# A change to a kernel

A Trainium2 kernel in raw Bass. Each change is traced through the code before it is run; then its result is given, and at the end why.

## The inputs

From the reference program:

~~~python
D_MODEL = 1024
BATCH = 1
SEQ = 512
DEPTH = 2
HEAD_DIM = 64
ROPE_DIM = HEAD_DIM // 4
ROPE_THETA = 500000.0
NORM_EPS = 1e-6
Q_BLOCK = 128
D_FF = 4 * D_MODEL
A_HEADS = 8
A_NOPE = HEAD_DIM - ROPE_DIM
A_KV_RANK = 256
IDX_HEADS = 8
IDX_DIM = 64
TOPK_MAX = 256
B_HEADS = 8
C_HEADS = 16
C_KV_GROUPS = 2
C_HPG = C_HEADS // C_KV_GROUPS
CMP_LEN = 32
CMP_STRIDE = 16
CMP_HIDDEN = 2 * HEAD_DIM
SEL_LEN = 64
SEL_N_MAX = 16
WINDOW = 512
N_BRANCH = 3
FORCE_SCORE = 1e4
AB_WIDTHS = (A_HEADS * HEAD_DIM, A_KV_RANK, ROPE_DIM, IDX_HEADS * IDX_DIM, IDX_DIM, IDX_HEADS,
             B_HEADS * HEAD_DIM, B_HEADS * HEAD_DIM, B_HEADS * HEAD_DIM, B_HEADS)
AB_IN = sum(AB_WIDTHS)
C_WIDTHS = (C_HEADS * HEAD_DIM,) + (C_KV_GROUPS * HEAD_DIM,) * 6 + (C_HEADS * N_BRANCH,)
C_IN = sum(C_WIDTHS)
MIX_WIDTH_AB = (A_HEADS + B_HEADS) * HEAD_DIM
MIX_WIDTH_C = C_HEADS * HEAD_DIM
N_EVEN = (DEPTH + 1) // 2
N_ODD = DEPTH // 2
DEPTH_2 = 1
CHUNK = 64
DA_HEADS = 4
DA_HEAD_DIM = 64
def setup_inputs(seed=0):
    out = dict(first_inputs(seed))
    for name, value in second_inputs(seed + 1).items():
        if name != "x":
            out[name + "_2"] = value
    return out
def setup_inputs(seed=0):
    import zlib
    import numpy as np
    out = dict(_drawn_inputs(seed))
    spreads = {}
    factors = {'a_kv_norm': 5.487,
     'a_kidx_norm': 2.954,
     'c_pe_k': 25.96,
     'c_pe_v': 5.017,
     'qn_g_2': 8.0,
     'kn_g_2': 5.425,
     'lam_q1_2': 5.761,
     'lam_k1_2': 5.164,
     'lam_q2_2': 10.753,
     'lam_k2_2': 2.804,
     'subln_g_2': 15.058,
     'sb_out_g_2': 13.511,
     'b_router_g_2': 21.704,
     'b_router_e_2': 23.264,
     'g_ffn_2': 5.74}
    for name, (base, spread) in spreads.items():
        noise = np.random.default_rng([zlib.crc32(name.encode()), seed]).standard_normal(out[name].shape)
        drawn = base * np.exp(spread * noise) if base else spread * noise
        out[name] = __import__('jax').numpy.asarray(drawn.astype(out[name].dtype))
    for name, factor in factors.items():
        out[name] = (out[name] * factor).astype(out[name].dtype)
    return out
~~~

## The kernel

This version passes the check below. Parts that the changes do not touch are left out, as marked.

~~~python
from contextlib import ExitStack
import numpy as np
import concourse.bass as bass
from concourse import mybir
from concourse.alu_op_type import AluOpType as ALU
F32 = mybir.dt.float32
I32 = mybir.dt.int32
U32 = mybir.dt.uint32
ACT = mybir.ActivationFunctionType
AX = mybir.AxisListType
P = 128
T = 512
D = 1024
KT = D // P
NB = T // P
D_FF = 4096
FT = D_FF // P
EPS = 1e-6
NEG = -1e30
TAKEN = -3e38
RING = 8
HD = 64
SCALE = HD ** -0.5
ROPE = 16
TOPK = 128
N_CMP, CMP_LEN, CMP_STRIDE = 31, 32, 16
NE, NG, EPG = 32, 4, 8
EH = 512
CAP = 128
BUCKETS = 32
LV = 640
LAMBDA_INIT = 0.8 - 0.6
N_AB, N_C, N_2, N_O = 24, 16, 24, 8
CH_AB = 0
CH_ABO = CH_AB + N_AB
CH_M0 = CH_ABO + N_O
CH_C = CH_M0 + 2 * FT
CH_CO = CH_C + N_C
CH_M1 = CH_CO + N_O
CH_2 = CH_M1 + 2 * FT
CH_2O = CH_2 + N_2
N_CH = CH_2O + N_O
def shape_constants():
    p = np.arange(P)
    f = np.float32
    c = {}
    c["ident"] = np.eye(P)
    c["ones"] = np.ones((P, P))
    c["pair_ones"] = (p[:, None] // HD == p[None, :] // HD)
# ... lines 50 to 81 left out
    ok = (n[None, None, :] < N_CMP) & (n[None, None, :] * CMP_STRIDE + CMP_LEN - 1 <= t)
    ok = np.repeat(ok[:, :, None, :], 2, axis=2)
    c["cmp_add"] = np.where(ok, 0.0, NEG).reshape(P, -1)
    c["cmp_one"] = ok.reshape(P, -1)
    rel = np.arange(LV) - (T - 1)
    half, exact = BUCKETS // 2, BUCKETS // 4
    m = np.abs(rel)
    mf = np.maximum(m, 1).astype(f)
    large = exact + (np.log(mf / f(exact)) / f(np.log(128 / exact)) * f(half - exact)).astype(np.int32)
    bucket = np.where(rel > 0, half, 0) + np.where(m < exact, m, np.minimum(large, half - 1))
    oh = np.zeros((P, LV))
    oh[bucket, np.arange(LV)] = 1.0
    c["buckets"] = oh
    c["iota"] = np.broadcast_to(np.arange(T), (P, T))
    c["rev8"] = np.broadcast_to(8.0 - np.arange(8), (P, 8))
    c["token"] = np.arange(NB)[None, :] * P + p[:, None]
    c["slot"] = p[:, None]
    return {n: np.ascontiguousarray(a, dtype=f) for n, a in c.items()}
class Packed:
    def __init__(self, parts):
        self.at, w = {}, 0
        for name, a in parts.items():
            self.at[name] = (w, a.shape[1])
            w += a.shape[1]
        self.width = w
        self.array = np.concatenate(list(parts.values()), axis=1)
    def view(self, ap, name):
        o, w = self.at[name]
        return ap[:, o:o + w]
def chunks(w):
    k, n = w.shape
    a = w.reshape(k // D, KT, P, n // P, P)
    return a.transpose(3, 0, 2, 1, 4).reshape(-1, P, KT * P)
def columns(w, cols):
    out = np.zeros((w.shape[0], len(cols)), w.dtype)
    cols = np.asarray(cols)
    out[:, cols >= 0] = w[:, cols[cols >= 0]]
    return out
# ... lines 120 to 175 left out
class Engine:
    def __init__(self, eng, sem):
        self.eng, self.sem, self.n = eng, sem, 0
    def done(self, ins):
        ins.then_inc(self.sem, 1)
        self.n += 1
        return self.sem, self.n
    def wait(self, *ticks):
        for t in ticks:
            if t is not None:
                self.eng.wait_ge(*t)
class Landing:
    def __init__(self, ap, sem):
        self.ap, self.sem = ap, sem
    def load(self, by, src, *released, dst=None):
        by.wait(*released)
        by.eng.dma_start(self.ap if dst is None else dst, src).then_inc(self.sem, 16)
    def wait(self, reader):
        reader.eng.wait_ge(self.sem, 16)
        reader.eng.sem_clear(self.sem)
class Events(dict):
    def __missing__(self, name):
        return None
class Core:
    def __init__(self):
        self.ev, self.names = Events(), 0
def program(nc, t, cpack, vpack, out, upto=None):
    core = Core()
    core.nc, core.t, core.cpack, core.vpack, core.out = nc, t, cpack, vpack, out
    with ExitStack() as stack:
        core.stack = stack
        begin(core)
        layer_ab(core)
        if upto != "a0":
            mlp(core, CH_M0, "g_m0")
        if upto not in ("a0", "m0"):
            layer_c(core)
        if upto not in ("a0", "m0", "a1"):
            mlp(core, CH_M1, "g_m1")
            norm(core, "g_fin", core.x)
        if upto not in ("a0", "m0", "a1", "fn"):
            layer_2(core)
        if upto is not None:
            dump_x(core)
            return
        moe(core)
def sb(core, name, shape, dt=F32, stack=None):
    core.names += 1
    return (stack or core.stack).enter_context(core.nc.sbuf_tensor(f"{name}_{core.names}", shape, dt)).ap()
def sem(core, name):
    return core.stack.enter_context(core.nc.semaphore(name))
def landing(core, name, shape, stack=None, dt=F32):
    return Landing(sb(core, name, shape, dt, stack), sem(core, "landed_" + name))
def barrier(core):
    for e in core.engines:
        if e.n:
            e.wait((e.sem, e.n))
    core.nc.multi_engine_barrier(list(core.nc.engines), sems_to_clear=core.ticks)
    for e in core.engines:
        e.n = 0
    core.ev.clear()
def loop(core, n):
    barrier(core)
    return core.nc.Fori(0, n)
def const(core, name):
    return core.cpack.view(core.consts, name)
def vec(core, name):
    return core.vpack.view(core.vecs.ap, name)
def begin(core):
    nc, t = core.nc, core.t
    names = ["PE", "ACT", "DVE", "POOL", "SP"]
    sems = [sem(core, "tick_" + n) for n in names]
    assert [s.num for s in sems] == list(range(sems[0].num, sems[0].num + 5))
    core.ticks = range(sems[0].num, sems[0].num + 5)
    engs = [nc.tensor, nc.scalar, nc.vector, nc.gpsimd, nc.sync]
    core.engines = [Engine(e, s) for e, s in zip(engs, sems)]
    core.pe, core.act, core.dve, core.pool, core.sp = core.engines
    core.x = sb(core, "x", [P, KT, T])
    core.u = sb(core, "u", [P, KT, T])
    core.small = sb(core, "small", [P, 512])
    core.rs = sb(core, "rs", [P, T])
    core.sq = [sb(core, f"square{b}", [P, T]) for b in range(2)]
    core.eps = sb(core, "eps", [P, 1])
    core.bank = [core.stack.enter_context(nc.psum_tensor(f"bank{b}", [P, T], F32)).ap() for b in range(8)]
    core.free = [None] * 8
    core.vecs = landing(core, "vecs", [P, core.vpack.width])
    core.cland = landing(core, "consts", [P, core.cpack.width])
    core.consts = core.cland.ap
    core.dense = core.stack.enter_context(ExitStack())
    core.ring = [landing(core, f"ring{s}", [P, KT, P], core.dense) for s in range(RING)]
    xl = Landing(core.x, sem(core, "landed_x"))
    xl.load(core.sp, t["xT"])
    core.cland.load(core.sp, t["consts"])
    core.vecs.load(core.sp, t["vecs"])
    for s in range(RING):
        core.ring[s].load(core.sp, chunk(core, s))
    for e in (core.pe, core.act, core.dve, core.pool):
        for l in (xl, core.cland, core.vecs):
            e.eng.wait_ge(l.sem, 16)
    core.dve.done(core.dve.eng.memset(core.eps, EPS))
    barrier(core)
def chunk(core, at):
    if isinstance(at, int):
        w = core.t["dense"][at:at + 1]
    else:
        w = core.t["dense"][bass.ds(at, 1)]
    return w.rearrange("o p (k m) -> p (o k) m", m=P)
def tile_products(core, slot, rhs, bank, start=True, stop=True, after=()):
    core.pe.wait(core.ev["bank read", bank] if start else None, *after)
    core.ring[slot].wait(core.pe)
    for k in range(KT):
        ins = core.pe.eng.matmul(core.bank[bank], core.ring[slot].ap[:, k, :], rhs(k),
                                 start=start and k == 0, stop=stop and k == KT - 1)
    return core.pe.done(ins)
def refill(core, slot, at, used):
    if at is None:
        return
    core.ring[slot].load(core.sp, chunk(core, at), used)
def evacuate(core, bank, dst, tick, n, after=()):
    e = (core.act, core.dve)[n % 2]
    e.wait(tick, *after)
    if n % 2:
        t = e.done(e.eng.tensor_copy(dst, core.bank[bank]))
    else:
        t = e.done(e.eng.copy(dst, core.bank[bank]))
    core.ev["bank read", bank] = t
    return t
def project(core, first, n, y):
    with loop(core, n // RING) as i:
        for j in range(RING):
            tick = tile_products(core, j, lambda k: core.u[:, k, :], j)
            refill(core, j, i * RING + (first + j + RING), tick)
            evacuate(core, j, y[:, bass.ds(i * RING + j, 1), :].rearrange("p o t -> p (o t)"), tick, j)
        barrier(core)
def add_projection(core, first, ready=()):
    for j in range(N_O):
        tick = tile_products(core, j, lambda k: core.u[:, k, :], j, after=ready)
        nxt = first + j + RING
        refill(core, j, nxt if nxt < N_CH else None, tick)
        core.dve.wait(tick)
        core.ev["bank read", j] = core.dve.done(core.dve.eng.tensor_tensor(
            core.x[:, j, :], core.x[:, j, :], core.bank[j], ALU.add))
    barrier(core)
def sum_squares(core, tiles, weights, bank, after=()):
    for k, src in enumerate(tiles):
        sq = core.sq[k % 2]
        core.act.wait(core.ev["square summed", k % 2], *after)
        t = core.act.done(core.act.eng.activation(sq, src, ACT.Square))
        core.pe.wait(t, core.ev["bank read", bank] if k == 0 else None)
        core.ev["square summed", k % 2] = core.pe.done(core.pe.eng.matmul(
            core.bank[bank], weights, sq, start=k == 0, stop=k == len(tiles) - 1))
    return core.ev["square summed", (len(tiles) - 1) % 2]
def inverse_root(core, dst, src, n, width_tick):
    core.act.wait(width_tick)
    t = core.act.done(core.act.eng.activation(dst, src, ACT.Ln, bias=core.eps[0:dst.shape[0]], scale=1.0 / n))
    core.act.wait(t)
    return t, core.act.done(core.act.eng.activation(dst, dst, ACT.Exp, scale=-0.5))
def norm(core, gain, dst):
    tick = sum_squares(core, [core.x[:, k, :] for k in range(KT)], const(core, "ones"), 7)
    core.ev["bank read", 7], t = inverse_root(core, core.rs, core.bank[7], D, tick)
    core.dve.wait(t)
    for k in range(KT):
        t = core.dve.done(core.dve.eng.scalar_tensor_tensor(
            dst[:, k, :], core.x[:, k, :], vec(core, gain)[:, k:k + 1], core.rs, ALU.mult, ALU.mult))
    barrier(core)
def mlp(core, first, gain):
    norm(core, gain, core.u)
    with ExitStack() as st:
        h = sb(core, "h", [P, FT, T], stack=st)
        r = [sb(core, f"relu{b}", [P, T], stack=st) for b in range(2)]
        with loop(core, FT // RING) as i:
            used = [None, None]
            for j in range(RING):
                tick = tile_products(core, j, lambda k: core.u[:, k, :], j)
                refill(core, j, i * RING + (first + j + RING), tick)
                core.act.wait(tick, used[j % 2])
                t = core.act.done(core.act.eng.activation(r[j % 2], core.bank[j], ACT.Relu))
                core.ev["bank read", j] = t
# ... lines 354 to 369 left out
def rope(core, dst, src, c, s, bank, tmp, ready=()):
    core.pe.wait(core.ev["bank read", bank], *ready)
    t = core.pe.done(core.pe.eng.matmul(core.bank[bank], const(core, "swap"), src, start=True, stop=True))
    core.dve.wait(*ready)
    core.dve.done(core.dve.eng.tensor_tensor(tmp[:, 0:T], src, const(core, c), ALU.mult))
    core.dve.wait(t)
    t = core.ev["bank read", bank] = core.dve.done(core.dve.eng.tensor_tensor(tmp[:, T:], core.bank[bank], const(core, s), ALU.mult))
    core.dve.wait(t)
    return core.dve.done(core.dve.eng.tensor_tensor(dst, tmp[:, 0:T], tmp[:, T:], ALU.add))
def to_tokens(core, dst, tiles, after=()):
    for b in range(NB):
        bank = b % 4
        core.pe.wait(core.ev["bank read", bank], *after)
        for m, src in enumerate(tiles):
            ins = core.pe.eng.transpose(core.bank[bank][:, m * P:(m + 1) * P], src[:, b * P:(b + 1) * P], const(core, "ident"))
# ... lines 385 to 387 left out
        copy = e.eng.tensor_copy if b % 2 else e.eng.copy
# ... lines 389 to 391 left out
def staged(core, units):
    depth = max(len(u) for u in units)
    for step in range(len(units) + depth - 1):
        for s in reversed(range(depth)):
            n = step - s
            if 0 <= n < len(units) and s < len(units[n]):
                units[n][s]()
def soft_buffers(core, st):
    core.E = [sb(core, f"exp{b}", [P, T], stack=st) for b in range(3)]
    core.ET = [sb(core, f"expT{b}", [P, T], stack=st) for b in range(2)]
    core.qs = sb(core, "q_pair", [P, T], stack=st)
    core.ks = sb(core, "k_pair", [P, T], stack=st)
    core.ro = sb(core, "rope_tmp", [P, 2 * T], stack=st)
    core.on = sb(core, "o_tokens", [P, NB, P], stack=st)
def softmax(core, n, b, logits, mask, ready):
# ... lines 407 to 409 left out
    def first():
        core.pe.wait(core.ev["bank read", lb], *ready)
        w = P * (b + 1)
        note["logits"] = core.pe.done(logits(core.bank[lb][:, 0:w], b))
    def second():
        w = P * (b + 1)
        core.dve.wait(note["logits"], core.ev["exp turned", n % 3])
        t = core.ev["bank read", lb] = core.dve.done(core.dve.eng.tensor_tensor_reduce(
            e[:, 0:w], core.bank[lb][:, 0:w], mask(b), -1.0, 3.0e38, ALU.add, ALU.min, neg))
        core.act.wait(t)
        note["exp"] = core.act.done(core.act.eng.activation(
            e[:, 0:w], e[:, 0:w], ACT.Exp, bias=neg, scale=-1.0, accum_out=total))
    note["e"], note["total"] = e, total
    return [first, second], note
def times_values(core, n, b, note, key, values, width, out, finish):
    tb, ob = 3 + n % 2, 5 + n % 2
    eT = core.ET[n % 2]
    def third():
        w = P * (b + 1)
        core.pe.wait(note[key], core.ev["bank read", tb])
        for j in range(b + 1):
            ins = core.pe.eng.transpose(core.bank[tb][:, j * P:(j + 1) * P], note["e"][:, j * P:(j + 1) * P], const(core, "ident"))
        t = core.pe.done(ins)
        core.ev["exp turned", note.get("slot", n % 3)] = t
        en = (core.act, core.dve)[n % 2]
        en.wait(t, core.ev["expT used", n % 2])
        copy = en.eng.tensor_copy if n % 2 else en.eng.copy
        note["eT"] = core.ev["bank read", tb] = en.done(copy(eT[:, 0:w], core.bank[tb][:, 0:w]))
    def fourth():
        core.pe.wait(note["eT"], core.ev["bank read", ob])
        for j in range(b + 1):
            ins = core.pe.eng.matmul(core.bank[ob][:, 0:width], eT[:, j * P:(j + 1) * P], values(j),
                                     start=j == 0, stop=j == b)
        t = core.ev["expT used", n % 2] = core.pe.done(ins)
        finish(core.bank[ob][:, 0:width], t, ob)
    return [third, fourth]
def normalised(core, n, dst, note):
    inv = core.small[:, 128 + n:129 + n]
    def finish(product, tick, ob):
        core.dve.wait(note["exp"])
        t = core.dve.done(core.dve.eng.reciprocal(inv, note["total"]))
        core.dve.wait(t, tick)
        core.ev["heads written"] = core.ev["bank read", ob] = core.dve.done(core.dve.eng.tensor_scalar(dst, product, inv, None, ALU.mult))
    return finish
def store_heads(core, m, ready, bank=7):
    core.pe.wait(core.ev["bank read", bank], *ready)
    for b in range(NB):
        ins = core.pe.eng.transpose(core.bank[bank][:, b * P:(b + 1) * P], core.on[:, b, :], const(core, "ident"))
    t = core.pe.done(ins)
    core.act.wait(t)
    core.ev["bank read", bank] = core.act.done(core.act.eng.copy(
        core.u[:, bass.ds(m, 1), :].rearrange("p o t -> p (o t)"), core.bank[bank]))
def causal(core, b):
    return const(core, "causal")[:, T - P * (b + 1):T]
def pair_products(core, a, q=None, k=None):
    q, k = q if q is not None else core.qs, k if k is not None else core.ks
    r = slice(a * HD, (a + 1) * HD)
    def logits(out, b):
        return core.pe.eng.matmul(out, q[r, b * P:(b + 1) * P], k[r, 0:P * (b + 1)], start=True, stop=True)
    return logits
def layer_ab(core):
    nc, pe, act, dve = core.nc, core.pe, core.act, core.dve
    norm(core, "g_a0", core.u)
    with ExitStack() as st:
        y = sb(core, "y_ab", [P, N_AB, T], stack=st)
        AQ, AQI, BQ, BK, CKV, MI, MF, BV = 0, 4, 8, 12, 16, 18, 19, 20
# ... lines 476 to 485 left out
        add = sb(core, "dsa_mask", [P, 3, T], stack=st)
# ... lines 487 to 561 left out
        for h in range(8):
            for r, src in ((0, a), (32, s)):
                row = HD * (h % 2) + r
                core.sp.eng.dma_start(cum[row:row + 1, h // 2, :], src[h:h + 1]).then_inc(cum_l.sem, 16)
        dve.eng.wait_ge(cum_l.sem, 16 * 16)
        t = dve.done(dve.eng.memset(fl, 0.0))
        t = dve.done(dve.eng.memset(fr, 0.0))
# ... lines 569 to 601 left out
            def products(a):
                main = pair_products(core, a)
                def logits(out, b):
                    r = slice(a * HD, (a + 1) * HD)
                    pe.eng.matmul(out, core.qs[r, b * P:(b + 1) * P], core.ks[r, 0:P * (b + 1)], start=True, stop=False)
                    return pe.eng.matmul(out, fl[r, b * P:(b + 1) * P], fr[r, 0:P * (b + 1)], start=False, stop=True)
                return logits
# ... lines 609 to 611 left out
def pair_attention(core, m, qt, products, mask, values, out=None):
    units, n = [], 0
    for b in range(NB):
        for a in range(2):
            s, note = softmax(core, n, b, products(a), mask, (qt,))
            dst = core.on[:, b, a * HD:(a + 1) * HD]
            val = lambda j, a=a: values[:, j, bass.ds(m * P + a * HD, HD)]
            units.append(s + times_values(core, n, b, note, "exp", val, HD, None, normalised(core, n, dst, note)))
            n += 1
    staged(core, units)
    store_heads(core, m if out is None else out, (core.ev["heads written"],))
def layer_c(core):
    pe, act, dve = core.pe, core.act, core.dve
    norm(core, "g_a1", core.u)
    with ExitStack() as st:
        y = sb(core, "y_c", [P, N_C, T], stack=st)
        KC, KS, KW, VC, VS, VW, GL = 8, 9, 10, 11, 12, 13, 14
# ... lines 629 to 657 left out
        xg = {n: sb(core, f"win_{n}", [P, CMP_LEN, 32], stack=st) for n in "kv"}
# ... lines 659 to 785 left out
    add_projection(core, CH_CO)
def gated(core, n, dst, note, gate, key, after):
    inv = core.small[:, 128 + n:129 + n]
    def finish(product, tick, ob):
        core.dve.wait(note["exp"])
        t = core.dve.done(core.dve.eng.reciprocal(inv, note["total"]))
        core.dve.wait(t, *after)
        t = core.dve.done(core.dve.eng.tensor_tensor(inv, inv, gate, ALU.mult))
        core.dve.wait(t, tick, core.ev["gated", key])
        core.ev["heads written"] = core.ev["bank read", ob] = core.ev["gated", key] = core.dve.done(
            core.dve.eng.scalar_tensor_tensor(dst, product, inv, dst, ALU.mult, ALU.add))
    return finish
def layer_2(core):
    pe, act, dve = core.pe, core.act, core.dve
    norm(core, "g_a2", core.u)
    with ExitStack() as st:
        y = sb(core, "y_2", [P, N_2, T], stack=st)
        DQ, DK, DV, SQ, SK, SV = 0, 4, 8, 12, 16, 20
# ... lines 804 to 812 left out
        scr = core.nc.dram_tensor("bias_scratch", [4, P * LV], F32, kind="Internal").ap()
# ... lines 814 to 826 left out
        for h in range(4):
            src = scr[h, P - 1:P - 1 + P * (LV - 1)].rearrange("(p c) -> p c", c=LV - 1)[:, 0:T]
            core.sp.eng.dma_start(bf.ap[:, h, :], src).then_inc(bf.sem, 16)
        lam = core.small[:, 400:404]
        lt = core.E[0][:, 0:P]
# ... lines 832 to 844 left out
        dve.done(dve.eng.tensor_scalar(gq, vec(core, "g_qn"), SCALE, None, ALU.mult))
        dve.eng.wait_ge(bf.sem, 64)
        t = dve.done(dve.eng.tensor_tensor(bf.ap, bf.ap, const(core, "chunked").unsqueeze(1).to_broadcast([P, 4, T]), ALU.add))
        bm = sb(core, "bias_head", [P, T], stack=st)
# ... lines 849 to 877 left out
        with loop(core, 4) as m:
# ... lines 879 to 882 left out
            for a in range(2):
                r = slice(a * HD, (a + 1) * HD)
                spt, zt, at = {}, {}, {}
                for j in range(3, -1, -1):
# ... lines 887 to 894 left out
                    core.ev["bank read", j] = zt[j] = t
                    dve.wait(t, core.ev["exp turned", j % 2])
                    t = dve.done(dve.eng.scalar_tensor_tensor(e, z, -1.0, z, ALU.mult, ALU.min))
                    act.wait(t)
# ... lines 899 to 903 left out
                for j in range(3, -1, -1):
# ... lines 905 to 916 left out
                    at[j] = act.done(act.eng.activation(zs[j][:, 0:w], zs[j][:, 0:w], ACT.Exp))
                pe.wait(core.ev["bank read", 6], *at.values())
                for b in range(NB):
                    for j in range(b + 1):
                        ins = pe.eng.matmul(core.bank[6][:, b * HD:(b + 1) * HD], zs[j][:, P * (b - j):P * (b - j + 1)],
                                            vb[:, j, bass.ds(m * P + a * HD, HD)], start=j == 0, stop=j == b)
                t = pe.done(ins)
                z_free = [t] * 4
                dve.wait(t)
                core.ev["bank read", 6] = core.ev["heads written"] = dve.done(dve.eng.tensor_copy(
                    core.on[:, :, r], core.bank[6][:, 0:NB * HD].rearrange("p (b d) -> p b d", d=HD)))
            head_norm(core, sq, core.on, 2 * NB, HD, vec(core, "sb_g").unsqueeze(1).to_broadcast([P, 2 * NB, HD]))
            store_heads(core, m + 4, (core.ev["heads written"],))
            barrier(core)
    add_projection(core, CH_2O)
def difference(core, b, n0, n1, note0, note1, lam):
    def stage():
        dve, w = core.dve, P * (b + 1)
        inv = core.small[:, 128 + 2 * b:130 + 2 * b]
# ... lines 936 to 943 left out
        t = dve.done(dve.eng.scalar_tensor_tensor(note0["e"][:, 0:w], note0["e"][:, 0:w], inv[:, 0:1], note1["e"][:, 0:w],
                                                  ALU.mult, ALU.subtract))
        core.ev["exp turned", n1 % 3] = t
        note0["diff"], note0["slot"] = t, n0 % 3
    return stage
def plain(core, b):
    def finish(product, tick, ob):
        core.dve.wait(tick)
        core.ev["heads written"] = core.ev["bank read", ob] = core.dve.done(core.dve.eng.tensor_copy(core.on[:, b, :], product))
    return finish
def head_norm(core, sq, o, n, width, gain):
    act, dve = core.act, core.dve
    st = core.small[:, 320:320 + n]
    ov = o.rearrange("p b d -> p (b d)").rearrange("p (n w) -> p n w", w=width)
    sv = sq.rearrange("p b d -> p (b d)").rearrange("p (n w) -> p n w", w=width)
    act.wait(core.ev["heads written"])
    t = act.done(act.eng.activation(sq, o, ACT.Square))
    dve.wait(t)
# ... lines 962 to 965 left out
    dve.wait(t)
    core.ev["heads written"] = dve.done(dve.eng.tensor_tensor(ov, ov, gain, ALU.mult))
def dump_x(core):
    s = sem(core, "dumped")
    core.sp.eng.dma_start(core.out, core.x).then_inc(s, 16)
    core.sp.eng.wait_ge(s, 16)
def moe(core):
    nc, pe, act, dve, pool, sp = core.nc, core.pe, core.act, core.dve, core.pool, core.sp
    core.dense.close()
    st = core.stack
    half = KT * EH // 2
    core.w = [{(n, h): landing(core, f"{n}_{q}{h}", [P, half], st) for n in ("e1", "e3", "e2") for h in range(2)}
              for q in range(2)]
    for q in range(2):
        for key in core.w[q]:
            load_expert(core, q, key, q)
    norm(core, "g_ffn", core.u)
    core.hscr = nc.dram_tensor("h_tokens", [T, D], F32, kind="Internal").ap()
    core.yscr = nc.dram_tensor("y_pairs", [2 * T, D], F32, kind="Internal").ap()
    core.meta = sb(core, "meta", [P, NB, NE, 4])
    core.pos = sb(core, "pos", [P, NB, NE])
    core.S = sb(core, "slot_onehot", [P, NB, P])
    core.xg = sb(core, "xg", [P, D])
    core.xT = [sb(core, f"xT{q}", [P, KT, P]) for q in range(2)]
    core.hN = sb(core, "hN", [P, EH])
    core.sig = sb(core, "sig", [P, EH])
    core.hT = sb(core, "hT", [P, EH // P, P])
    core.oN = [sb(core, f"oN{q}", [P, D]) for q in range(2)]
    core.mt = [sb(core, f"mt{q}", [P, 4]) for q in range(2)]
    core.idx = [sb(core, f"idx{q}", [P, 2], I32) for q in range(2)]
    core.gathered, core.scattered = sem(core, "gathered"), sem(core, "scattered")
    core.slot_out = sb(core, "slot_out", [P, 1])
    count = sb(core, "count", [P, 2], I32)
    route(core, count)
    dve.done(dve.eng.memset(core.xg, 0.0))
    barrier(core)
    dispatch(core, 0, 0, 0, 0)
    turn(core, 0, 0)
    for e in range(2):
        expert(core, e, e, e + 1, refill=e + 2)
    barrier(core)
    with nc.Fori(1, NE // 2 - 1) as i:
        for q in range(2):
            expert(core, q, i * 2 + q, i * 2 + (q + 1), refill=i * 2 + (q + 2))
        barrier(core)
    expert(core, 0, NE - 2, NE - 1)
    expert(core, 1, NE - 1, None)
    pool.eng.wait_ge(core.scattered, NE * 16)
    barrier(core)
    most = nc.values_load(count[0:1, 0:1], min_val=0, max_val=T)
    with nc.If(most > CAP):
        with nc.Fori(0, NE) as e:
            with nc.Fori(1, T // CAP) as c:
                for key in core.w[0]:
                    load_expert(core, 0, key, e)
                block = e * (T // CAP - 1) + (c + (NE - 1))
                dispatch(core, 0, e, c, block)
                turn(core, 0, block)
                expert(core, 0, block, None)
                core.pool.eng.wait_ge(core.scattered, block * 16 + 16)
                core.pool.eng.sem_inc(core.pool.sem, 1)
                core.pool.n += 1
                barrier(core)
    nc.end_ifs()
    barrier(core)
    add_choices(core)
def load_expert(core, q, key, e, *used):
    name, h = key
    w = core.t[name][e:e + 1] if isinstance(e, int) else core.t[name][bass.ds(e, 1)]
    n = core.w[q][key].ap.shape[1]
    core.w[q][key].load(core.sp, w[:, :, h * n:(h + 1) * n].rearrange("o p n -> p (o n)"), *used)
def first_of_equals(core, onehot, values, best, tmp, mr, n):
    dve = core.dve
    bc = lambda v: v.unsqueeze(2).to_broadcast([P, NB, n])
    t = dve.done(dve.eng.tensor_tensor(tmp, values, bc(best), ALU.is_equal))
    dve.wait(t)
    t = dve.done(dve.eng.tensor_tensor(tmp, tmp, const(core, "rev8")[:, 0:n].unsqueeze(1).to_broadcast([P, NB, n]), ALU.mult))
    dve.wait(t)
    t = dve.done(dve.eng.tensor_reduce(mr, tmp, AX.X, ALU.max))
    dve.wait(t)
    t = dve.done(dve.eng.tensor_tensor(onehot, tmp, bc(mr), ALU.is_equal))
    dve.wait(t)
def route(core, count):
    pe, act, dve = core.pe, core.act, core.dve
    with ExitStack() as st:
        wr = landing(core, "w_router", [P, KT, NG + NE], st)
        wr.load(core.sp, core.t["router"])
        stage = [sb(core, f"h_stage{q}", [P, D], stack=st) for q in range(2)]
        stored = [sem(core, f"h_stored{q}") for q in range(2)]
        for b in range(NB):
            for h in range(2):
                bank = 4 + 2 * (b % 2) + h
                pe.wait(core.ev["bank read", bank])
                for k in range(4):
                    ins = pe.eng.transpose(core.bank[bank][:, k * P:(k + 1) * P], core.u[:, 4 * h + k, b * P:(b + 1) * P], const(core, "ident"))
                t = pe.done(ins)
                e = (act, dve)[h]
                e.wait(t)
                if b >= 2:
                    e.eng.wait_ge(stored[b % 2], 16 * (b // 2))
                copy = e.eng.tensor_copy if h else e.eng.copy
                t = core.ev["bank read", bank] = e.done(copy(stage[b % 2][:, h * T:(h + 1) * T], core.bank[bank]))
                core.sp.wait(t)
            core.sp.eng.dma_start(core.hscr[b * P:(b + 1) * P, :], stage[b % 2]).then_inc(stored[b % 2], 16)
        wr.wait(pe)
        n = NG + NE
        pe.wait(core.ev["bank read", 0])
        for b in range(NB):
            for k in range(KT):
                ins = pe.eng.matmul(core.bank[0][:, b * n:(b + 1) * n], core.u[:, k, b * P:(b + 1) * P], wr.ap[:, k, :],
                                    start=k == 0, stop=k == KT - 1)
        t = pe.done(ins)
# ... lines 1078 to 1091 left out
        def step(ins):
            dve.wait(dve.done(ins))
# ... lines 1094 to 1126 left out
        flat = lambda v: v.rearrange("p b g e -> p b (g e)")
        tok = const(core, "token").unsqueeze(2).to_broadcast([P, NB, NE])
        step(dve.eng.tensor_copy(core.meta[:, :, :, 0], tok))
        step(dve.eng.scalar_tensor_tensor(flat(big), tok, 2.0, flat(a2), ALU.mult, ALU.add))
        step(dve.eng.tensor_copy(core.meta[:, :, :, 1], flat(big)))
        step(dve.eng.tensor_tensor(flat(a1), flat(a1), bc(g1, NE), ALU.mult))
        step(dve.eng.tensor_tensor(flat(a2), flat(a2), bc(g2, NE), ALU.mult))
        step(dve.eng.tensor_tensor(core.meta[:, :, :, 2], flat(a1), flat(a2), ALU.add))
        step(dve.eng.memset(core.meta[:, :, :, 3], 1.0))
        mf = flat(m)
        pe.wait((dve.sem, dve.n))
        for b in range(NB):
            ins = pe.eng.matmul(core.bank[1][:, b * NE:(b + 1) * NE], const(core, "tri_before"), mf[:, b, :], start=True, stop=b == 0)
            for j in range(b):
                ins = pe.eng.matmul(core.bank[1][:, b * NE:(b + 1) * NE], const(core, "ones"), mf[:, j, :], start=False, stop=j == b - 1)
        for b in range(NB):
            ins = pe.eng.matmul(core.bank[2][:, 0:NE], const(core, "ones"), mf[:, b, :], start=b == 0, stop=b == NB - 1)
        dve.wait(pe.done(ins))
        step(dve.eng.tensor_tensor(core.pos, mf, core.bank[1][:, 0:NB * NE].rearrange("p (b e) -> p b e", e=NE), ALU.mult))
        step(dve.eng.tensor_tensor(core.pos, core.pos, mf, ALU.add))
        step(dve.eng.tensor_scalar(core.pos, core.pos, -1.0, None, ALU.add))
        step(dve.eng.tensor_reduce(gm[:, 0:1], core.bank[2][:, 0:NE], AX.X, ALU.max))
        step(dve.eng.tensor_copy(count[:, 0:1], gm[:, 0:1]))
        dve.done(dve.eng.memset(core.slot_out, float(4 * T)))
        for q in range(2):
            core.pool.eng.wait_ge(stored[q], 32)
            core.sp.eng.wait_ge(stored[q], 32)
        barrier(core)
def dispatch(core, q, e, c, scatters):
    pe, dve, pool = core.pe, core.dve, core.pool
    dve.eng.wait_ge(core.scattered, scatters * 16)
    iota = const(core, "iota")[:, c * CAP:(c + 1) * CAP] if isinstance(c, int) else const(core, "iota")[:, bass.ds(c * CAP, CAP)]
    at = slice(e, e + 1) if isinstance(e, int) else bass.ds(e, 1)
    for b in range(NB):
        t = dve.done(dve.eng.tensor_scalar(core.S[:, b, :], iota, core.pos[:, b, at], None, ALU.is_equal))
    pe.wait(t, core.ev["bank read", 7])
    for b in range(NB):
        ins = pe.eng.matmul(core.bank[7][:, 0:4], core.S[:, b, :], core.meta[:, b, at, :].rearrange("p o c -> p (o c)"),
                            start=b == 0, stop=b == NB - 1)
    t = pe.done(ins)
    dve.wait(t)
    mt, idx = core.mt[q], core.idx[q]
    t = core.ev["bank read", 7] = dve.done(dve.eng.tensor_copy(mt, core.bank[7][:, 0:4]))
    dve.wait(t)
    t = dve.done(dve.eng.tensor_scalar(mt[:, 3:4], mt[:, 3:4], -4.0 * T, 4.0 * T, ALU.mult, ALU.add))
    dve.wait(t)
    t = dve.done(dve.eng.tensor_scalar(idx, mt[:, 0:2], mt[:, 3:4], None, ALU.add))
    pool.wait(t, core.ev["xg turned"])
    pool.eng.indirect_dma_start(core.xg, None, core.hscr, bass.IndirectOffsetOnAxis(ap=idx[:, 0:1].bitcast(U32), axis=0),
                                bounds_check=T - 1, oob_is_err=False).then_inc(core.gathered, 16)
def turn(core, q, block):
    pe = core.pe
    pe.eng.wait_ge(core.gathered, block * 16 + 16)
    for h in range(2):
        pe.wait(core.ev["bank read", h])
        for k in range(4):
            kk = 4 * h + k
            ins = pe.eng.transpose(core.bank[h][:, k * P:(k + 1) * P], core.xg[:, kk * P:(kk + 1) * P], const(core, "ident"))
        t = pe.done(ins)
        e = (core.act, core.dve)[h]
        e.wait(t, core.ev["xT used", q])
        copy = e.eng.tensor_copy if h else e.eng.copy
        core.ev["bank read", h] = e.done(copy(core.xT[q][:, 4 * h:4 * h + 4, :].rearrange("p k t -> p (k t)"), core.bank[h]))
    core.ev["xg turned"] = t
    core.ev["xT written"] = (core.ev["bank read", 0], core.ev["bank read", 1])
def expert(core, q, block, nxt, refill=None):
    pe, act, dve, pool = core.pe, core.act, core.dve, core.pool
    w, xT = core.w[q], core.xT[q]
    pe.wait(*(core.ev["xT written"] or ()))
    def product(bank, name):
        pe.wait(core.ev["bank read", bank])
        for h in range(2):
            w[name, h].wait(pe)
            for k in range(4):
                ins = pe.eng.matmul(core.bank[bank], xT[:, 4 * h + k, :], w[name, h].ap[:, k * EH:(k + 1) * EH],
                                    start=h + k == 0, stop=h == 1 and k == 3)
            t = pe.done(ins)
            if refill is not None:
                load_expert(core, q, (name, h), refill, t)
        return t
    t = product(2, "e1")
    act.wait(t, core.ev["hN turned"])
    t1 = act.done(act.eng.activation(core.sig, core.bank[2], ACT.Exp, scale=-1.0))
    dve.wait(t1)
    dve.wait(dve.done(dve.eng.tensor_scalar(core.sig, core.sig, 1.0, None, ALU.add)))
    dve.wait(dve.done(dve.eng.reciprocal(core.sig, core.sig)))
    t1 = core.ev["bank read", 2] = dve.done(dve.eng.tensor_tensor(core.sig, core.sig, core.bank[2], ALU.mult))
    if nxt is not None:
        dispatch(core, 1 - q, nxt, 0, block)
    t = core.ev["xT used", q] = product(3, "e3")
    dve.wait(t, t1)
    th = core.ev["bank read", 3] = dve.done(dve.eng.tensor_tensor(core.hN, core.sig, core.bank[3], ALU.mult))
    if nxt is not None:
        turn(core, 1 - q, block + 1)
    pe.wait(th, core.ev["bank read", 4])
    for k in range(EH // P):
        ins = pe.eng.transpose(core.bank[4][:, k * P:(k + 1) * P], core.hN[:, k * P:(k + 1) * P], const(core, "ident"))
    t = core.ev["hN turned"] = pe.done(ins)
    act.wait(t, core.ev["hT used"])
    t = core.ev["bank read", 4] = act.done(act.eng.copy(core.hT.rearrange("p k t -> p (k t)"), core.bank[4]))
    pe.wait(t, core.ev["bank read", 5], core.ev["bank read", 6])
    for h in range(2):
        w["e2", h].wait(pe)
        for k in range(2):
            for n in range(2):
                ins = pe.eng.matmul(core.bank[5 + n], core.hT[:, 2 * h + k, :], w["e2", h].ap[:, k * D + n * T:k * D + (n + 1) * T],
                                    start=h + k == 0, stop=h == 1 and k == 1)
        t = pe.done(ins)
        if refill is not None:
            load_expert(core, q, ("e2", h), refill, t)
    core.ev["hT used"] = t
    gate, o = core.mt[q][:, 2:3], core.oN[q]
    for en in (act, dve):
        en.wait(t)
        en.eng.wait_ge(core.scattered, block * 16)
    core.ev["bank read", 5] = act.done(act.eng.activation(o[:, 0:T], core.bank[5], ACT.Copy, scale=gate))
    core.ev["bank read", 6] = dve.done(dve.eng.tensor_scalar(o[:, T:], core.bank[6], gate, None, ALU.mult))
    pool.wait(core.ev["bank read", 5], core.ev["bank read", 6])
    pool.eng.indirect_dma_start(core.yscr, bass.IndirectOffsetOnAxis(ap=core.idx[q][:, 1:2].bitcast(U32), axis=0), o, None,
                                bounds_check=2 * T - 1, oob_is_err=False).then_inc(core.scattered, 16)
def add_choices(core):
    pe, act, dve, sp = core.pe, core.act, core.dve, core.sp
    pairs = [Landing(core.u[:, 4 * q:4 * q + 4, :].rearrange("p k t -> p (k t)"), sem(core, f"pairs{q}")) for q in range(2)]
    outs = [core.oN[q] for q in range(2)]
    out_sem = [sem(core, f"out{q}") for q in range(2)]
    y = core.yscr.rearrange("(t c) d -> t (c d)", c=2)
    used = [None, None]
    for b in range(NB):
        q = b % 2
        pairs[q].load(sp, y[b * P:(b + 1) * P, :], used[q])
        pr = pairs[q].ap
        pairs[q].wait(dve)
        if b >= 2:
            dve.eng.wait_ge(out_sem[q], 16)
        t = dve.done(dve.eng.tensor_tensor(outs[q], pr[:, 0:D], pr[:, D:], ALU.add))
        used[q] = t
        dve.wait(t)
        for h in range(2):
            bank = 2 * q + h
            pe.wait(core.ev["bank read", bank])
            for k in range(4):
                ins = pe.eng.transpose(core.bank[bank][:, k * P:(k + 1) * P], core.x[:, 4 * h + k, b * P:(b + 1) * P], const(core, "ident"))
            dve.wait(pe.done(ins))
            o = outs[q][:, h * T:(h + 1) * T]
            t = core.ev["bank read", bank] = dve.done(dve.eng.tensor_tensor(o, o, core.bank[bank], ALU.add))
        act.wait(t)
        act.eng.dma_start(core.out[b * P:(b + 1) * P, :], outs[q]).then_inc(out_sem[q], 16)
    for q in range(2):
        sp.eng.wait_ge(out_sem[q], 32)
def kernel(**inputs):
    import concourse.bacc as bacc
    from concourse.bass_utils import run_bass_kernel_spmd
    arrays, vpack = lay_out({n: np.asarray(a) for n, a in inputs.items()})
    cpack = Packed(shape_constants())
    arrays["consts"], arrays["vecs"] = cpack.array, vpack.array
    arrays = {n: np.ascontiguousarray(a) for n, a in arrays.items()}
    nc = bacc.Bacc("TRN2", target_bir_lowering=False, num_devices=1)
    t = {n: nc.dram_tensor("in_" + n, a.shape, mybir.dt.from_np(a.dtype), kind="ExternalInput").ap() for n, a in arrays.items()}
    out = nc.dram_tensor("out", [T, D], F32, kind="ExternalOutput").ap()
# ... lines 1286 to 1289 left out
~~~

## The check

Each version is built for the chip and then run in the instruction-level simulator with its race detector on. The run must end, and the outputs must be finite and agree with the reference within bounds. A version can fail by a data race, a semaphore race, a deadlock, NaN or inf, wrong values, a read of memory that it has not written, or a refusal by the build. The simulator fills memory that was never written with NaN and refuses most reads of bytes that still belong to an earlier tile.

## Change 1, to the kernel above

~~~diff
--- before.py
+++ after.py
@@ -27,6 +27,7 @@
 NE, NG, EPG = 32, 4, 8
 EH = 512
 CAP = 128
+SETS = 4
 BUCKETS = 32
 LV = 640
 LAMBDA_INIT = 0.8 - 0.6
@@ -226,11 +227,12 @@
     return core.stack.enter_context(core.nc.semaphore(name))
 def landing(core, name, shape, stack=None, dt=F32):
     return Landing(sb(core, name, shape, dt, stack), sem(core, "landed_" + name))
-def barrier(core):
+def barrier(core, pool=True):
     for e in core.engines:
         if e.n:
             e.wait((e.sem, e.n))
-    core.nc.multi_engine_barrier(list(core.nc.engines), sems_to_clear=core.ticks)
+    meet = [e for e in core.nc.engines if pool or e != mybir.EngineType.Pool]
+    core.nc.multi_engine_barrier(meet, sems_to_clear=core.ticks)
     for e in core.engines:
         e.n = 0
     core.ev.clear()
@@ -990,27 +992,30 @@
     core.hN = sb(core, "hN", [P, EH])
     core.sig = sb(core, "sig", [P, EH])
     core.hT = sb(core, "hT", [P, EH // P, P])
-    core.oN = [sb(core, f"oN{q}", [P, D]) for q in range(2)]
-    core.mt = [sb(core, f"mt{q}", [P, 4]) for q in range(2)]
-    core.idx = [sb(core, f"idx{q}", [P, 2], I32) for q in range(2)]
-    core.gathered, core.scattered = sem(core, "gathered"), sem(core, "scattered")
+    core.oN = [sb(core, f"oN{j}", [P, D]) for j in range(SETS)]
+    core.mt = [sb(core, f"mt{j}", [P, 4]) for j in range(SETS)]
+    core.idx = [sb(core, f"idx{j}", [P, 2], I32) for j in range(SETS)]
+    core.gathered, core.scattered = sem(core, "gathered"), [sem(core, f"scattered{j}") for j in range(SETS)]
+    core.idx_ready, core.o_ready = sem(core, "idx_ready"), sem(core, "o_ready")
     core.slot_out = sb(core, "slot_out", [P, 1])
     count = sb(core, "count", [P, 2], I32)
     route(core, count)
     dve.done(dve.eng.memset(core.xg, 0.0))
     barrier(core)
-    dispatch(core, 0, 0, 0, 0)
-    turn(core, 0, 0)
+    dispatch(core, 0, 0, 0, 0)()
+    for h in range(2):
+        turn(core, 0, 0, h)
     for e in range(2):
-        expert(core, e, e, e + 1, refill=e + 2)
-    barrier(core)
-    with nc.Fori(1, NE // 2 - 1) as i:
-        for q in range(2):
-            expert(core, q, i * 2 + q, i * 2 + (q + 1), refill=i * 2 + (q + 2))
-        barrier(core)
-    expert(core, 0, NE - 2, NE - 1)
-    expert(core, 1, NE - 1, None)
-    pool.eng.wait_ge(core.scattered, NE * 16)
+        expert(core, e, e, 0, e + 1, refill=e + 2)
+    barrier(core, pool=False)
+    with nc.Fori(0, (NE - 4) // SETS) as i:
+        for s in range(2, 2 + SETS):
+            expert(core, s % SETS, i * SETS + s, i + s // SETS, i * SETS + (s + 1), refill=i * SETS + (s + 2))
+        barrier(core, pool=False)
+    for e in (NE - 2, NE - 1):
+        expert(core, e % SETS, e, e // SETS, e + 1 if e + 1 < NE else None)
+    for j in range(SETS):
+        pool.eng.wait_ge(core.scattered[j], NE // SETS * 16)
     barrier(core)
     most = nc.values_load(count[0:1, 0:1], min_val=0, max_val=T)
     with nc.If(most > CAP):
@@ -1018,11 +1023,13 @@
             with nc.Fori(1, T // CAP) as c:
                 for key in core.w[0]:
                     load_expert(core, 0, key, e)
-                block = e * (T // CAP - 1) + (c + (NE - 1))
-                dispatch(core, 0, e, c, block)
-                turn(core, 0, block)
-                expert(core, 0, block, None)
-                core.pool.eng.wait_ge(core.scattered, block * 16 + 16)
+                extra = e * (T // CAP - 1) + (c - 1)
+                rounds = extra + NE // SETS
+                dispatch(core, 0, e, c, rounds)()
+                for h in range(2):
+                    turn(core, 0, extra + NE, h)
+                expert(core, 0, extra + NE, rounds, None)
+                core.pool.eng.wait_ge(core.scattered[0], rounds * 16 + 16)
                 core.pool.eng.sem_inc(core.pool.sem, 1)
                 core.pool.n += 1
                 barrier(core)
@@ -1050,7 +1057,7 @@
     with ExitStack() as st:
         wr = landing(core, "w_router", [P, KT, NG + NE], st)
         wr.load(core.sp, core.t["router"])
-        stage = [sb(core, f"h_stage{q}", [P, D], stack=st) for q in range(2)]
+        stage = core.oN[0:2]
         stored = [sem(core, f"h_stored{q}") for q in range(2)]
         for b in range(NB):
             for h in range(2):
@@ -1152,50 +1159,56 @@
             core.pool.eng.wait_ge(stored[q], 32)
             core.sp.eng.wait_ge(stored[q], 32)
         barrier(core)
-def dispatch(core, q, e, c, scatters):
+def dispatch(core, j, e, c, rounds):
     pe, dve, pool = core.pe, core.dve, core.pool
-    dve.eng.wait_ge(core.scattered, scatters * 16)
     iota = const(core, "iota")[:, c * CAP:(c + 1) * CAP] if isinstance(c, int) else const(core, "iota")[:, bass.ds(c * CAP, CAP)]
     at = slice(e, e + 1) if isinstance(e, int) else bass.ds(e, 1)
+    dve.wait(core.ev["S used"])
     for b in range(NB):
-        t = dve.done(dve.eng.tensor_scalar(core.S[:, b, :], iota, core.pos[:, b, at], None, ALU.is_equal))
-    pe.wait(t, core.ev["bank read", 7])
-    for b in range(NB):
-        ins = pe.eng.matmul(core.bank[7][:, 0:4], core.S[:, b, :], core.meta[:, b, at, :].rearrange("p o c -> p (o c)"),
-                            start=b == 0, stop=b == NB - 1)
+        slots = dve.done(dve.eng.tensor_scalar(core.S[:, b, :], iota, core.pos[:, b, at], None, ALU.is_equal))
+    def rest():
+        pe.wait(slots, core.ev["bank read", 7])
+        for b in range(NB):
+            ins = pe.eng.matmul(core.bank[7][:, 0:4], core.S[:, b, :], core.meta[:, b, at, :].rearrange("p o c -> p (o c)"),
+                                start=b == 0, stop=b == NB - 1)
+        t = core.ev["S used"] = pe.done(ins)
+        dve.wait(t)
+        dve.eng.wait_ge(core.scattered[j], rounds * 16)
+        mt, idx = core.mt[j], core.idx[j]
+        t = core.ev["bank read", 7] = dve.done(dve.eng.tensor_copy(mt, core.bank[7][:, 0:4]))
+        dve.wait(t)
+        t = dve.done(dve.eng.tensor_scalar(mt[:, 3:4], mt[:, 3:4], -4.0 * T, 4.0 * T, ALU.mult, ALU.add))
+        dve.wait(t)
+        dve.eng.tensor_scalar(idx, mt[:, 0:2], mt[:, 3:4], None, ALU.add).then_inc(core.idx_ready, 1)
+        pool.eng.wait_ge(core.idx_ready, 1)
+        pool.eng.sem_clear(core.idx_ready)
+        pool.eng.indirect_dma_start(core.xg, None, core.hscr, bass.IndirectOffsetOnAxis(ap=idx[:, 0:1].bitcast(U32), axis=0),
+                                    bounds_check=T - 1, oob_is_err=False).then_inc(core.gathered, 16)
+    return rest
+def turn(core, q, block, h):
+    pe = core.pe
+    if h == 0:
+        pe.eng.wait_ge(core.gathered, block * 16 + 16)
+    pe.wait(core.ev["bank read", h])
+    for k in range(4):
+        kk = 4 * h + k
+        ins = pe.eng.transpose(core.bank[h][:, k * P:(k + 1) * P], core.xg[:, kk * P:(kk + 1) * P], const(core, "ident"))
     t = pe.done(ins)
-    dve.wait(t)
-    mt, idx = core.mt[q], core.idx[q]
-    t = core.ev["bank read", 7] = dve.done(dve.eng.tensor_copy(mt, core.bank[7][:, 0:4]))
-    dve.wait(t)
-    t = dve.done(dve.eng.tensor_scalar(mt[:, 3:4], mt[:, 3:4], -4.0 * T, 4.0 * T, ALU.mult, ALU.add))
-    dve.wait(t)
-    t = dve.done(dve.eng.tensor_scalar(idx, mt[:, 0:2], mt[:, 3:4], None, ALU.add))
-    pool.wait(t, core.ev["xg turned"])
-    pool.eng.indirect_dma_start(core.xg, None, core.hscr, bass.IndirectOffsetOnAxis(ap=idx[:, 0:1].bitcast(U32), axis=0),
-                                bounds_check=T - 1, oob_is_err=False).then_inc(core.gathered, 16)
-def turn(core, q, block):
-    pe = core.pe
-    pe.eng.wait_ge(core.gathered, block * 16 + 16)
-    for h in range(2):
-        pe.wait(core.ev["bank read", h])
-        for k in range(4):
-            kk = 4 * h + k
-            ins = pe.eng.transpose(core.bank[h][:, k * P:(k + 1) * P], core.xg[:, kk * P:(kk + 1) * P], const(core, "ident"))
-        t = pe.done(ins)
-        e = (core.act, core.dve)[h]
-        e.wait(t, core.ev["xT used", q])
-        copy = e.eng.tensor_copy if h else e.eng.copy
-        core.ev["bank read", h] = e.done(copy(core.xT[q][:, 4 * h:4 * h + 4, :].rearrange("p k t -> p (k t)"), core.bank[h]))
-    core.ev["xg turned"] = t
-    core.ev["xT written"] = (core.ev["bank read", 0], core.ev["bank read", 1])
-def expert(core, q, block, nxt, refill=None):
+    e = (core.act, core.dve)[h]
+    e.wait(t, core.ev["xT used", q])
+    copy = e.eng.tensor_copy if h else e.eng.copy
+    core.ev["bank read", h] = core.ev["xT written", h] = e.done(
+        copy(core.xT[q][:, 4 * h:4 * h + 4, :].rearrange("p k t -> p (k t)"), core.bank[h]))
+def expert(core, j, block, rounds, nxt, refill=None):
     pe, act, dve, pool = core.pe, core.act, core.dve, core.pool
+    q, after = j % 2, (j + 1) % SETS
     w, xT = core.w[q], core.xT[q]
-    pe.wait(*(core.ev["xT written"] or ()))
+    if nxt is not None:
+        rest = dispatch(core, after, nxt, 0, rounds + 1 if after == 0 else rounds)
     def product(bank, name):
         pe.wait(core.ev["bank read", bank])
         for h in range(2):
+            pe.wait(core.ev["xT written", h])
             w[name, h].wait(pe)
             for k in range(4):
                 ins = pe.eng.matmul(core.bank[bank], xT[:, 4 * h + k, :], w[name, h].ap[:, k * EH:(k + 1) * EH],
@@ -1207,25 +1220,31 @@
     t = product(2, "e1")
     act.wait(t, core.ev["hN turned"])
     t1 = act.done(act.eng.activation(core.sig, core.bank[2], ACT.Exp, scale=-1.0))
+    if nxt is not None:
+        rest()
     dve.wait(t1)
     dve.wait(dve.done(dve.eng.tensor_scalar(core.sig, core.sig, 1.0, None, ALU.add)))
     dve.wait(dve.done(dve.eng.reciprocal(core.sig, core.sig)))
     t1 = core.ev["bank read", 2] = dve.done(dve.eng.tensor_tensor(core.sig, core.sig, core.bank[2], ALU.mult))
-    if nxt is not None:
-        dispatch(core, 1 - q, nxt, 0, block)
     t = core.ev["xT used", q] = product(3, "e3")
     dve.wait(t, t1)
     th = core.ev["bank read", 3] = dve.done(dve.eng.tensor_tensor(core.hN, core.sig, core.bank[3], ALU.mult))
     if nxt is not None:
-        turn(core, 1 - q, block + 1)
+        turn(core, 1 - q, block + 1, 0)
     pe.wait(th, core.ev["bank read", 4])
     for k in range(EH // P):
         ins = pe.eng.transpose(core.bank[4][:, k * P:(k + 1) * P], core.hN[:, k * P:(k + 1) * P], const(core, "ident"))
     t = core.ev["hN turned"] = pe.done(ins)
+    hT, half = core.hT.rearrange("p k t -> p (k t)"), EH // 2
+    dve.wait(t, core.ev["hT used"])
+    hT_written = [dve.done(dve.eng.tensor_copy(hT[:, 0:half], core.bank[4][:, 0:half]))]
     act.wait(t, core.ev["hT used"])
-    t = core.ev["bank read", 4] = act.done(act.eng.copy(core.hT.rearrange("p k t -> p (k t)"), core.bank[4]))
-    pe.wait(t, core.ev["bank read", 5], core.ev["bank read", 6])
+    hT_written.append(act.done(act.eng.copy(hT[:, half:], core.bank[4][:, half:])))
+    core.ev["bank read", 4] = hT_written[1]
+    if nxt is not None:
+        turn(core, 1 - q, block + 1, 1)
     for h in range(2):
+        pe.wait(hT_written[h] if h else None, *(() if h else hT_written))
         w["e2", h].wait(pe)
         for k in range(2):
             for n in range(2):
@@ -1235,15 +1254,17 @@
         if refill is not None:
             load_expert(core, q, ("e2", h), refill, t)
     core.ev["hT used"] = t
-    gate, o = core.mt[q][:, 2:3], core.oN[q]
-    for en in (act, dve):
-        en.wait(t)
-        en.eng.wait_ge(core.scattered, block * 16)
-    core.ev["bank read", 5] = act.done(act.eng.activation(o[:, 0:T], core.bank[5], ACT.Copy, scale=gate))
-    core.ev["bank read", 6] = dve.done(dve.eng.tensor_scalar(o[:, T:], core.bank[6], gate, None, ALU.mult))
-    pool.wait(core.ev["bank read", 5], core.ev["bank read", 6])
-    pool.eng.indirect_dma_start(core.yscr, bass.IndirectOffsetOnAxis(ap=core.idx[q][:, 1:2].bitcast(U32), axis=0), o, None,
-                                bounds_check=2 * T - 1, oob_is_err=False).then_inc(core.scattered, 16)
+    gate, o = core.mt[j][:, 2:3], core.oN[j]
+    act.wait(t)
+    act.eng.wait_ge(core.scattered[j], rounds * 16)
+    act.eng.activation(o[:, 0:T], core.bank[5], ACT.Copy, scale=gate).then_inc(core.o_ready, 1)
+    dve.wait(t)
+    dve.eng.wait_ge(core.scattered[j], rounds * 16)
+    dve.eng.tensor_scalar(o[:, T:], core.bank[6], gate, None, ALU.mult).then_inc(core.o_ready, 1)
+    pool.eng.wait_ge(core.o_ready, 2)
+    pool.eng.sem_clear(core.o_ready)
+    pool.eng.indirect_dma_start(core.yscr, bass.IndirectOffsetOnAxis(ap=core.idx[j][:, 1:2].bitcast(U32), axis=0), o, None,
+                                bounds_check=2 * T - 1, oob_is_err=False).then_inc(core.scattered[j], 16)
 def add_choices(core):
     pe, act, dve, sp = core.pe, core.act, core.dve, core.sp
     pairs = [Landing(core.u[:, 4 * q:4 * q + 4, :].rearrange("p k t -> p (k t)"), sem(core, f"pairs{q}")) for q in range(2)]
~~~

### Trace

**Step 1. Hunks in order.**
- `SETS = 4` is added.
- `barrier` gains `pool=True`. With False, Pool is left out of the meeting; ticks are still cleared.
- `oN`, `mt` and `idx` grow from 2 to 4 buffers. `scattered` becomes four semaphores; `idx_ready` and `o_ready` are new.
- The expert loop becomes `Fori(0, 7)` with four experts a trip, ended by a Pool-less barrier. The last two experts follow it without a barrier between them.
- The overflow branch gets `extra` and `rounds`.
- `stage` in `route` becomes `core.oN[0:2]`.
- `dispatch` splits into the S writes and `rest()`. Pool waits on `idx_ready`.
- `turn` does one half per call.
- `expert`: `rest()` after the first activation, `hT` copied by DVE and ACT halves out of bank 4, PE's waits on `"bank read", 5` and `6` removed, the output handed to Pool through `o_ready`.

**Step 2. Loop counts.** Experts 0 and 1 run before the loop. Trip i=0 has s=2,3,4,5: sets 2,3,0,1, rounds 0,0,1,1, refill 4 to 7. Trip i=3 has experts 14 to 17, rounds 3,3,4,4. Trip i=6 has 26 to 29, rounds 6,6,7,7, refill up to 31. Then 30 and 31 use sets 2 and 3 with rounds 7. Set 2 was scattered by 2,6,...,26: seven times, 112 = 7*16. The final waits ask 8*16 per set, and each set has eight experts. The counts agree.

**Step 3. Reuse of mt, idx and oN.** Could `rest()` overwrite `mt[j]` while an older scatter uses `idx[j]`? `dve.eng.wait_ge(core.scattered[j], rounds * 16)` precedes the copy. For expert 3 dispatching set 0, rounds+1 = 1, so expert 0's scatter has landed; that scatter also follows both output writes that read the gate. The same wait guards `o`. This closes.

**Step 4. S and xg.** S is rewritten after `"S used"`, or after a barrier that includes PE. A gather overwrites `xg` only after DVE's idx increment; DVE has by then passed the earlier `turn(..., 1)` copy, which waited for PE's transposes. The h=0 transposes are earlier on PE, whose matmuls complete in program order. Closed by `e.wait(t, core.ev["xT used", q])`.

**Step 5. idx_ready.** Can DVE increment again before Pool's clear? Pool clears before issuing the gather. PE's `turn` waits on that gather, and DVE's h=1 copy waits on PE, all before the next `rest()`. Each clear is ordered before the next increment, across the Pool-less barrier too.

**Step 6. o_ready inside the run.** Expert e's Pool order is gather for e+1, wait `o_ready` 2, clear, scatter. In expert e+1 the gather for e+2 follows that clear on Pool, and PE waits on that gather before the e2 products. So the e+1 increments come after the clear, whenever `nxt` exists.

**Step 7. o_ready at expert 31.** Here `nxt` is None: no gather and no turn. ACT waits for PE's t and `scattered[3] >= 112`, met by expert 27. PE waits on weights (SP) and on ACT and DVE ticks. None follows Pool's `sem_clear(core.o_ready)` of expert 30. Expert 31's `then_inc(core.o_ready, 1)` is therefore unordered with that clear. If Pool were late, an increment would be erased and Pool would wait for ever. In normal timing the clear is microseconds earlier, but no semaphore states the order. This is a semaphore-race finding, met at the last expert only.

**Step 8. Banks 5 and 6.** The explicit PE waits went. Expert e+1's e2 products wait for both `hT_written` ticks. ACT's hT copy follows ACT's bank 5 read in its queue, and DVE's likewise follows the bank 6 read. ACT and DVE are strict FIFO. Each new copy also carries a larger tick, but the output reads themselves increment `o_ready`, not that tick. The Trainium skill describes the next DVE op as starting once the pipe is empty, with exceptions for data visibility; PE writing after a whole later copy has completed is a much weaker demand. Little risk is left here.

**Step 9. Bank 4.** After the transposes:
`dve.wait(t, core.ev["hT used"])`, then `tensor_copy(hT[:, 0:half], core.bank[4][:, 0:half])`;
`act.wait(t, core.ev["hT used"])`, then `copy(hT[:, half:], core.bank[4][:, half:])`.
Half is 256 fp32 columns, 1 KiB. Both halves lie in the one 2 KiB bank, on all 128 partitions, so in all four quadrants. Is there an order between the two reads? ACT does not wait for `hT_written[0]`, and DVE does not wait for ACT. Both are released by the same PE tick. Before it, DVE's last work is the hN multiply that PE itself waited for; ACT's is the xT half 0 copy, usually done by then. So the two 256-column reads normally start together.

The Trainium skill's page on PSUM (Partial Sum Buffer) says that two different engines on one bank and quadrant at once collide, that a ScalarE read against a VectorE read is included, that disjoint columns do not help, and that colliding readers mostly get wrong data. The earlier code gave the whole bank 4 read to ACT alone.

Does some other line separate them? `core.ev["bank read", 4] = hT_written[1]` orders only the next PE write. Nothing separates the reads. This is met in expert 0.

**Step 10. Bank 4 rewritten.** The next expert's transposes wait on `th` and ACT's tick, or on `th` alone after a barrier. The DVE read is covered because PE waited on both entries of `hT_written` before e2. This closes.

**Step 11. Stage in oN.** `stage` writes `oN[0:2]`, and its DMA reads are waited for by Pool and SP at `stored[q], 32` before a full barrier. The first expert output comes later. SBUF: two more oN tiles add 8 KiB, and the 8 KiB of `h_stage` on top leave, so the peak in `route` grows only by the small mt and idx tiles.

**Step 12. Overflow branch.** Extra block 0: rounds 8, set 0, `scattered[0] >= 128`, gather count 33*16. After the pass Pool waits 144 and bumps its tick, and the full barrier follows. Consistent. The middle of `route` is left out and does not bear on this.

**Step 13. Weighing.** Two places stay open. The bank 4 reads by ACT and DVE, released by one tick, form an unordered same-bank pair from the first expert on; the clear of `o_ready` against expert 31 is unordered only at the end. The first is met earlier and in nearly every schedule, so a PSUM bank conflict is the likeliest first failure, with the semaphore race as the next candidate. What remains uncertain is whether the check treats two reads of one bank as a conflict.

Verdict before the run: it fails with a data race (chance of passing: 22 in 100).

### Result

The version failed with a data race.

~~~text
PsumBankConflict: PSUM bank conflict (core 0): Activation READ(bank4) and the earlier DVE READ(bank4) both use PSUM bank 4, partitions 0-31, and nothing orders them: the earlier instruction is DVE instruction #2003 and engine Activation is only synchronized with DVE instructions through #2002.
Prior Instruction I-5969 : DVE TensorCopy wait:S[tick_PE]>=10 out=[dt.float32@hT_111_set:[[512, 128], [1, 256]]] in=[dt.float32@bank4_set:[[512, 128], [1, 256]]]  update:S[tick_DVE]++1
Current Instruction I-5971 : ACT TensorCopy wait:S[tick_PE]>=10 out=[dt.float32@hT_111_set+256:[[512, 128], [1, 256]]] in=[dt.float32@bank4_set+256:[[512, 128], [1, 256]]]  update:S[tick_ACT]++1
~~~

## Trying a fix

Step 9 found it: I-5969, DVE #2003, and I-5971 on ACT both read bank 4 after `tick_PE` 10, with ACT synchronized only through #2002. The halves need separate banks; bank 3 is free after `th`. Step 7's clear is mended with per-set `o_ready`, ordered by `scattered[j]`.

~~~diff
--- before.py
+++ after.py
@@ -997,5 +997,5 @@
     core.idx = [sb(core, f"idx{j}", [P, 2], I32) for j in range(SETS)]
     core.gathered, core.scattered = sem(core, "gathered"), [sem(core, f"scattered{j}") for j in range(SETS)]
-    core.idx_ready, core.o_ready = sem(core, "idx_ready"), sem(core, "o_ready")
+    core.idx_ready, core.o_ready = sem(core, "idx_ready"), [sem(core, f"o_ready{j}") for j in range(SETS)]
     core.slot_out = sb(core, "slot_out", [P, 1])
     count = sb(core, "count", [P, 2], I32)
@@ -1234,5 +1234,5 @@
     pe.wait(th, core.ev["bank read", 4])
     for k in range(EH // P):
-        ins = pe.eng.transpose(core.bank[4][:, k * P:(k + 1) * P], core.hN[:, k * P:(k + 1) * P], const(core, "ident"))
+        ins = pe.eng.transpose(core.bank[4 - k // 2][:, k * P:(k + 1) * P], core.hN[:, k * P:(k + 1) * P], const(core, "ident"))
     t = core.ev["hN turned"] = pe.done(ins)
     hT, half = core.hT.rearrange("p k t -> p (k t)"), EH // 2
@@ -1240,6 +1240,6 @@
     hT_written = [dve.done(dve.eng.tensor_copy(hT[:, 0:half], core.bank[4][:, 0:half]))]
     act.wait(t, core.ev["hT used"])
-    hT_written.append(act.done(act.eng.copy(hT[:, half:], core.bank[4][:, half:])))
-    core.ev["bank read", 4] = hT_written[1]
+    hT_written.append(act.done(act.eng.copy(hT[:, half:], core.bank[3][:, half:])))
+    core.ev["bank read", 4], core.ev["bank read", 3] = hT_written
     if nxt is not None:
         turn(core, 1 - q, block + 1, 1)
@@ -1258,10 +1258,10 @@
     act.wait(t)
     act.eng.wait_ge(core.scattered[j], rounds * 16)
-    act.eng.activation(o[:, 0:T], core.bank[5], ACT.Copy, scale=gate).then_inc(core.o_ready, 1)
+    act.eng.activation(o[:, 0:T], core.bank[5], ACT.Copy, scale=gate).then_inc(core.o_ready[j], 1)
     dve.wait(t)
     dve.eng.wait_ge(core.scattered[j], rounds * 16)
-    dve.eng.tensor_scalar(o[:, T:], core.bank[6], gate, None, ALU.mult).then_inc(core.o_ready, 1)
-    pool.eng.wait_ge(core.o_ready, 2)
-    pool.eng.sem_clear(core.o_ready)
+    dve.eng.tensor_scalar(o[:, T:], core.bank[6], gate, None, ALU.mult).then_inc(core.o_ready[j], 1)
+    pool.eng.wait_ge(core.o_ready[j], 2)
+    pool.eng.sem_clear(core.o_ready[j])
     pool.eng.indirect_dma_start(core.yscr, bass.IndirectOffsetOnAxis(ap=core.idx[j][:, 1:2].bitcast(U32), axis=0), o, None,
                                 bounds_check=2 * T - 1, oob_is_err=False).then_inc(core.scattered[j], 16)
~~~

DVE now reads bank 4 and ACT bank 3. PE waits for `th`, DVE's last read of bank 3, before transposing there, and the next `e3` product waits for ACT's copy. Set 3's increments at expert 31 follow expert 27's clear through its scatter. Three more semaphores are needed; SBUF and PSUM totals stay. The remaining risk is a fault further on in the Pool-less loop or the removed waits on banks 5 and 6, so passing is likely but not sure. Chance of passing: 77 in 100.

The patched version passed the check.

The pass confirms that, with both mends in, the check finds no fault; neither mend was run alone, and the patched version was not run on a chip. Putting the second half in bank 3 cures the conflict and keeps both engines' copies unordered against each other. It gives up no part of the change: bank 3 is held until ACT's copy, which PE awaits before the `e2` products anyway. Separate banks were one cure and not a need: a wait of ACT's copy for `hT_written[0]` would also have ordered the two reads.

## Why change 1 failed

The rule is in the Trainium skill's PSUM page: two engines on one bank and quadrant must be kept apart, read against read included, and disjoint columns are no defence. The first kernel obeyed it because ACT alone copied bank 4. By the measurements there a chip is harmed: overlapping reads raise `PSUM_COLLISION` and mostly return wrong data; this kernel on a chip is not run.

The trace in hindsight. Step 9 decided it, with the right cause and place: its "met in expert 0" agrees with `tick_PE` >= 10. Its "usually done by then" about ACT's earlier copy is a timing guess, though the missing order does not depend on it. The doubt in step 13, whether two reads of one bank count as a conflict, is settled by the message. Step 7's second fault, the unordered clear of `o_ready` against expert 31, is not in the patched version: its increments go to `o_ready[3]`, last cleared for expert 27, whose scatter ACT and DVE wait for. The check stopped before that place, so its own failure is not run.

To carry over. When two of TensorE, ScalarE and VectorE access PSUM, as when a copy out of it is split between ScalarE and VectorE, check whether the two accesses touch one bank and quadrant and, if so, that one engine waits for the other; disjoint columns and reads on both sides are no protection.
